# A change to a kernel

A Trainium2 kernel in raw Bass. Each change is traced through the code before it is run; then its result is given, and at the end why.

## The inputs

From the reference program:

~~~python
D_MODEL = 1024
BATCH = 1
SEQ = 512
DEPTH = 2
NORM_EPS = 1e-6
D_FF = 2816
D_MIX = D_MODEL
MLA_HEADS = 8
MLA_NOPE_DIM = 64
MLA_ROPE_DIM = 32
MLA_V_DIM = 64
MLA_QK_DIM = MLA_NOPE_DIM + MLA_ROPE_DIM
MLA_Q_RANK = 256
MLA_KV_RANK = 128
MLA_WIDTH = MLA_HEADS * MLA_V_DIM
ROPE_THETA = 10000.0
Q_BLOCK = 128
CONV_WIDTH = D_MIX // 4
CONV_KERNEL = 31
HY_WIDTH = D_MIX - MLA_WIDTH - CONV_WIDTH
HY_ORDER = 2
HY_SHORT_KERNEL = 3
HY_EMB_DIM = 33
HY_FILTER_DIM = 64
HY_FAST_DECAY_PCT = 0.3
HY_SLOW_DECAY_PCT = 1.5
HY_DECAY_TARGET = 1e-2
HY_FILTER_OUT = HY_ORDER * 2 * HY_WIDTH
IN_MLA_Q = MLA_Q_RANK
IN_MLA_KV = MLA_KV_RANK
IN_MLA_KPE = MLA_ROPE_DIM
IN_CONV = 2 * CONV_WIDTH
IN_HY = (HY_ORDER + 1) * HY_WIDTH
OFF_Q = 0
OFF_KV = OFF_Q + IN_MLA_Q
OFF_KPE = OFF_KV + IN_MLA_KV
OFF_CONV = OFF_KPE + IN_MLA_KPE
OFF_HY = OFF_CONV + IN_CONV
IN_COLS = OFF_HY + IN_HY
DEPTH_2 = 1
MEM_LEN = 256
HEAD_DIM = 64
NSA_HEADS = 16
NSA_KV_GROUPS = 4
CMP_LEN = 32
CMP_STRIDE = 16
def setup_inputs(seed=0):
    out = dict(first_inputs(seed))
    for name, value in second_inputs(seed + 1).items():
        if name != "x":
            out[name + "_2"] = value
    return out
def setup_inputs(seed=0):
    import zlib
    import numpy as np
    out = dict(_drawn_inputs(seed))
    spreads = {}
    factors = {'conv_ln_b': 2.895,
     'hy_filt_freq': 5.54,
     'g_mix_2': 3.128,
     'cmp_pos_k_2': 64.0,
     'cmp_pos_v_2': 64.0,
     'b_rg_a_2': 33.855,
     'b_rg_i_2': 8.0,
     'g_mem_2': 8.0,
     'g_mlp_2': 10.204,
     'g_final_2': 8.065,
     'conv_b_2': 3.632}
    for name, (base, spread) in spreads.items():
        noise = np.random.default_rng([zlib.crc32(name.encode()), seed]).standard_normal(out[name].shape)
        drawn = base * np.exp(spread * noise) if base else spread * noise
        out[name] = __import__('jax').numpy.asarray(drawn.astype(out[name].dtype))
    for name, factor in factors.items():
        out[name] = (out[name] * factor).astype(out[name].dtype)
    return out
~~~

## The kernel

This version passes the check below. Parts that the changes do not touch are left out, as marked.

~~~python
import itertools
import math
from contextlib import ExitStack
import numpy as np
import concourse.bass as bass
from concourse import mybir
F32 = mybir.dt.float32
F32R = mybir.dt.float32r
I32 = mybir.dt.int32
ALU = mybir.AluOpType
ACT = mybir.ActivationFunctionType
AX = mybir.AxisListType
P = 128
T = 512
# ... lines 15 to 19 left out
DEPTH = 2
# ... lines 21 to 24 left out
TAPS = 31
# ... lines 26 to 34 left out
XHEADS = 4
PARTS2 = (12, 12, 8)
BLOCKS2 = (("gm2", 8), ("k", 4), ("q", 8), ("v", 4), ("g", 1), ("c", 4), ("gm0", 8))
BESIDE = [b for p in range(8) for b in [("gm0", p)] + ([("q", p + 1)] if p < 7 else []) + [("gm2", p)]]
STEPS1 = ((8, 8, 8), (12, 8))
W_IN = (0, 2, 1, 3) + tuple(range(4, 14))
CHUNKS = [c for p in range(8) for c in ((4, 8, 8, 4) if p < 7 else (4, 8, 4, 0))]
FIRST = [sum(CHUNKS[0:s]) for s in range(len(CHUNKS) + 1)]
RING = 4
SPLIT = 2
PIECES = 4
SLOT = 12 * P
MAGIC = 1.5 * 2.0 ** 23
TWO_PI = (6.28125, 1.93500518798828125e-3, 3.0199159819567e-7)
NEG = -1e30
FLOOR = -1e29
LAYER_COLS = [("g_ffn1", 8), ("g_mix", 8), ("g_q", 2), ("g_kv", 1), ("conv_w", 2 * TAPS), ("conv_b", 2),
              ("ln_g", 2), ("ln_b", 2), ("short_w", 18), ("short_b", 6), ("fb", 3), ("freq", 1),
              ("hy_d", 4), ("g_out", 8), ("g_ffn2", 8)]
# ... lines 54 to 59 stand in the diff
        for name, n in LAYER_COLS:
            places[name, layer] = at
            at += n
    for name, n in LAST_COLS:
        places[name] = at
        at += n
    return places, at
def stream():
    first = {8: 0, 10: 0, 12: 0}
    out = []
    def add(k, n):
        out.append((k, first[k], n))
        first[k] += n
    def ffn(parts, per):
        for part in parts:
            add(8, per * part)
            add(part, 8)
    for _ in range(DEPTH):
        ffn(PARTS, 2)
# ... lines 79 to 86 left out
    for name, count in BLOCKS2:
        at[name] = first[8]
        first[8] += count
# ... lines 90 to 100 left out
    before = FIRST[s - 1] if s else 0
# ... lines 102 to 104 left out
class Walk:
    def __init__(self):
        self.n = self.m = self.aux = self.sq = self.norm = self.full = self.split = 0
        self.tables = self.hid = self.rope = self.unit = self.part = self.item = self.vec = self.act = self.loads = self.sums = self.gate = 0
# ... lines 109 to 121 left out
def build(nc, d):
# ... lines 123 to 125 left out
    with ctx:
# ... lines 127 to 129 left out
        K1 = 1024
        KB2 = T * 4
        X_AT, U_AT, RING_AT = 0, 16 * K1, 48 * K1
        H_AT = 96 * K1
# ... lines 134 to 157 left out
        mx, nb, sums, e0, ri = (place(name, [P, 8, 8], F32, at + 1536 + 256 * k)
                                for k, name in enumerate(("mx", "nb", "sums", "e0", "ri")))
        weighed, inverse = mx[:, 0, :], nb[:, 0, :]
        mxc, sumc, ric, floors = (place(name, [P, 8], F32, at + 1536 + 5 * 256 + 32 * k)
                                  for k, name in enumerate(("mxc", "sumc", "ric", "floors")))
        assert at + 1536 + 5 * 256 + 4 * 32 <= 175 * K1
        R_AT = 175 * K1
        def mid(name, shape, at, dt=F32):
            return place(name, shape, dt, at)
        hm_q = mid("hm_q", [P, 4, T], H_AT)
        a_in = mid("a_in", [P, 2, T], R_AT + 8 * K1)
        g_sig = mid("g_sig", [P, 2, T], R_AT + 12 * K1)
        y_mla = mid("y_mla", [P, 4, T], R_AT + 8 * K1)
        tails = place("tails", [P, 8, SLOT], F32, RING_AT)[:, :, KC * P:SLOT]
        hy, y_conv = tails[:, 0:6, :], tails[:, 6:8, :]
        PADW = T + TAPS - 1
        conv_pad = mid("conv_pad", [P, 2, PADW], H_AT + 8 * K1)
        f_w4 = mid("f_w4", [HYF, 1024], R_AT)
        decay = [mid(f"decay{i}", [P, T], R_AT + (4 + 10 * i) * K1) for i in range(2)]
        f_h = [mid(f"f_h{i}", [HYF, T], R_AT + (6 + 2 * i) * K1) for i in range(2)]
        f_n = mid("f_n", [P, T], R_AT + 10 * K1)
        f_a = mid("f_a", [P, T], R_AT + 12 * K1)
        f_sum = mid("f_sum", [P, 2, 2, HYC], R_AT + 8 * K1)
        f_front = mid("f_front", [P, 2, HYC], R_AT + 12 * K1)
        f_z = mid("f_z", [EMB, T], R_AT + 16 * K1)
        f_w1 = mid("f_w1", [EMB, HYF], R_AT + 18 * K1)
        f_w23 = mid("f_w23", [HYF, 2, HYF], R_AT + 18 * K1 + 256)
        fsum = mid("fsum", [P, TB, 2, HYC], R_AT + 16 * K1)
        fdif = mid("fdif", [P, TB, 2, HYC], R_AT + 24 * K1)
        dft = mid("dft", [P, 2, 2, 2, T // 2], R_AT)
        spec = mid("spec", [P, 2, 2, 2, 2, HYC], R_AT + 16 * K1)
        odds = [mid(f"odds{i}", [P, T], H_AT + 12 * K1 + 512 + 2 * i * K1) for i in range(2)]
        idft = mid("idft", [P, 2, 2, T], U_AT + 8 * K1)
        idft0 = [mid(f"idft0{j}", [P, 2, T], TMP_AT + (4 + 5 * j) * KB2) for j in range(2)]
        v_tok = mid("v_tok", [P, TB, HYC], H_AT + 24 * K1)
        v_pm = mid("v_pm", [P, 2, 2, HYC], H_AT + 28 * K1)
        y_pm = mid("y_pm", [P, 2, 2, HYC], H_AT + 32 * K1)
        prod = mid("prod", [P, 2, 2, HYC], H_AT + 16 * K1 + 512)
        y_spec = mid("y_spec", [P, 2, 2, 2, HYC], H_AT + 40 * K1)
        odds1 = [odds[0], mid("odds_last", [P, T], R_AT + 14 * K1)]
        v_tok1 = mid("v_tok1", [P, TB, HYC], U_AT + 28 * K1)
        v_pm1 = mid("v_pm1", [P, 2, 2, HYC], U_AT + 16 * K1)
        prod1 = mid("prod1", [P, 2, 2, HYC], U_AT + 20 * K1)
        y_spec1 = mid("y_spec1", [P, 2, 2, 2, HYC], U_AT + 24 * K1)
        y_pm1 = hy[:, 0:2, :].rearrange("p s (h c) -> p s h c", h=2)
        HYENA = ((odds, v_tok, v_pm, prod, y_pm, y_spec), (odds1, v_tok1, v_pm1, prod1, y_pm1, y_spec1))
        qn, kvn = hm_q[:, 0:2, :], hm_q[:, 2:3, :]
        q_all = mid("q_all", [P, HEADS, T], H_AT + 16 * K1)
        k_all = mid("k_all", [P, HEADS, T], H_AT + 32 * K1)
        v_all = mid("v_all", [P, TB, T], U_AT)
# ... lines 208 to 213 stand in the diff
        w_ra = mid("w_ra", [P, 2, KC, P], H_AT)
        xc = [mid(f"xc{i}", [P, T], H_AT + (8 + 2 * i) * K1) for i in range(2)]
        kx = mid("kx", [P, 2, MEM], H_AT + 12 * K1)
        vx = mid("vx", [P, 2, MEM], H_AT + 14 * K1)
        rs, sqt, gm1, rw, ra, rh = (mid(name, [P, T], H_AT + (16 + 2 * i) * K1)
                                    for i, name in enumerate(("rs", "sqt", "gm1", "rw", "ra", "rh")))
        lamt = mid("lamt", [P, 8, KC], H_AT + 28 * K1)
        mem_t = mid("mem_t", [P, KC, MEM], R_AT + 20 * K1)
        mem_sq = mid("mem_sq", [P, KC, MEM], H_AT + 29 * K1)
        mem_hi = mid("mem_hi", [P, KC, MEM], H_AT + 29 * K1, F32R)
        mem_lo = mid("mem_lo", [P, KC, MEM], H_AT + 37 * K1, F32R)
        qx = mid("qx", [P, 2, T], R_AT + 16 * K1)
        ox = mid("ox", [P, 2, T], R_AT + 28 * K1)
        w_xo = mid("w_xo", [P, 2, D], R_AT + 20 * K1)
        gm2 = sg[1]
        prob_x = [mid(f"prob_x{i}", [P, MEM], TMP_AT + 4 * KB2 + i * MEM * 4) for i in range(6)]
        ptx = [mid(f"ptx{i}", [P, 4, P], H_AT + (40 + 2 * i) * K1) for i in range(2)]
        q2 = mid("q2", [P, KC, T], H_AT)
# ... lines 232 to 235 left out
        c_blk = mid("c_blk", [P, 16, GROUPS, NCMP], R_AT + 20 * K1)
# ... lines 237 to 262 left out
        def sem(name):
            return ctx.enter_context(nc.semaphore(name))
# ... lines 265 to 281 left out
        dve_link = sem("dve_link")
        vec_ready = sem("vec_ready")
# ... lines 284 to 295 left out
        mem_squared = sem("mem_squared")
        mem_scaled = sem("mem_scaled")
        mem_high = sem("mem_high")
        mem_low = sem("mem_low")
        x_full = sem("x_full")
        x_max = sem("x_max")
        x_exp = sem("x_exp")
        x_norm = sem("x_norm")
        x_turned = sem("x_turned")
        x_taken = sem("x_taken")
        x_values = sem("x_values")
        x_out = sem("x_out")
        c_less = sem("c_less")
        c_exp = sem("c_exp")
        c_norm = sem("c_norm")
        c_turned = sem("c_turned")
        c_taken = sem("c_taken")
        o_taken = sem("o_taken")
        consts_in = sem("consts_in")
# ... lines 315 to 320 stand in the diff
        f_prod = sem("f_prod")
        turn_done = sem("turn_done")
        turn_taken = sem("turn_taken")
        fwd_done = sem("fwd_done")
        odd_taken = sem("odd_taken")
        even_taken = sem("even_taken")
        first_tables_in = sem("first_tables_in")
        back_done = sem("back_done")
        rope_turned = sem("rope_turned")
        rope_taken = sem("rope_taken")
        rope_put = sem("rope_put")
        f_angle = sem("f_angle")
        f_sine = sem("f_sine")
        f_folded = sem("f_folded")
        f_total = sem("f_total")
        dft_in = sem("dft_in")
        spec_full = sem("spec_full")
        spec_odd = sem("spec_odd")
        spec_taken = sem("spec_taken")
# ... lines 340 to 344 left out
        def col(name, layer, k, rows=P):
            c = places[(name, layer) if layer is not None else name] + k
            return cols[0:rows, c:c + 1]
# ... lines 348 to 401 left out
        def _(sp):
# ... lines 403 to 406 left out
            for k, first, count in plan:
# ... lines 408 to 410 left out
                    if i is not None or n + j >= RING:
                        sp.wait_ge(w_split, at_turn(n + j - RING + 1, RING, i))
                    index = first + j if i is None else i * RING + (first + j)
                    block_ = src[bass.ds(index, 1)].rearrange("o p f -> (o p) f")
                    sp.dma_start(w_raw[slot][:, 0:k * P], block_).then_inc(w_loaded[slot], 16)
                if count % RING:
                    for j in range(count):
                        load(j)
                else:
                    for j in range(RING):
                        load(j)
                    with sp.Fori(1, count // RING) as i:
                        for j in range(RING):
                            load(j, i)
                n += count
            for c in range(KC):
                sp.wait_ge(out_ready, c + 1)
                sp.dma_start(d["out"][:, c, :], out_t[:, c, :]).then_inc(out_written, 16)
# ... lines 429 to 435 stand in the diff
                    raw = w_raw[m % RING][:, 0:k * P]
                    hi = w_hi[m % SPLIT][:, 0:k * P]
                    lo = w_lo[m % SPLIT][:, 0:k * P]
                    pool.wait_ge(w_loaded[m % RING], at_turn(16 * (m // RING + 1), 16, i))
                    if i is not None:
                        pool.sem_inc(pool_tick, 1)
                    if i is not None or m >= SPLIT:
                        pool.wait_ge(gemm_done, at_turn(m - SPLIT + 1, RING, i))
                        if i is not None:
                            pool.sem_inc(pool_tick, 1)
                    pool.tensor_scalar(hi, raw, 1.0, 1.0, ALU.mult, ALU.mult).then_inc(w_hi_ready, 1)
                    pool.wait_ge(w_hi_ready, at_turn(m + 1, RING, i))
                    size = k * P // PIECES
                    for q in range(PIECES):
                        part = slice(q * size, q * size + size)
                        ins = pool.tensor_tensor(lo[:, part], raw[:, part], hi[:, part].bitcast(F32), ALU.subtract)
                    ins.then_inc(w_split, 1)
                if count % RING:
                    for j in range(count):
                        split(j)
# ... lines 456 to 461 stand in the diff
                n += count
        @block.tensor
        def _(pe):
            w = Walk()
            def open_bank(m, i=None):
                if i is not None or m >= 4:
                    pe.wait_ge(taken[m % 4], at_turn(m // 4, 1, i))
                return ring[m % 4]
            def multiply(n, out, k, rhs_hi, rhs_lo, i=None, ready=None, order=None):
                pe.wait_ge(w_split, at_turn(n + 1, RING, i))
                hi, lo = weights(n, k)
                for s, c in enumerate(order or range(k)):
                    if ready is not None:
                        ready(s)
                    pe.matmul(out, hi[:, c, :], rhs_hi(c), start=(s == 0), stop=False)
                    pe.matmul(out, hi[:, c, :], rhs_lo(c), start=False, stop=False)
                    mm = pe.matmul(out, lo[:, c, :], rhs_hi(c), start=False, stop=(s == k - 1))
                mm.then_inc(gemm_done, 1)
# ... lines 480 to 507 left out
            def looped(count, body):
                for j in range(4):
                    body(j, None)
                with pe.Fori(1, count // 4) as i:
                    for j in range(4):
                        body(j, i)
                w.n += count
                w.m += count
            def ffn(parts, per, steps=None, layer=0):
                at = 0
                for p, part in enumerate(parts):
# ... lines 519 to 522 left out
                    for count in steps[p] if steps else (per * part,):
                        looped(count, up)
# ... lines 525 to 536 left out
            def filter_products(layer, at):
# ... lines 538 to 546 left out
                elif at >= 4:
# ... lines 548 to 568 left out
            def attention(units, beside_slot):
# ... lines 570 to 572 left out
                for s in range(len(units) + VALUES):
# ... lines 574 to 593 left out
                    if s >= VALUES and (s - VALUES) % 2 == 1:
# ... lines 595 to 599 left out
                        for b in range(nb_):
                            for c in range(nc_):
                                last = b == nb_ - 1 and c == nc_ - 1
                                for u, k in both:
                                    mm = pe.matmul(product[w.item % 2][u["rows"], P * u["i"]:P * u["i"] + P],
                                                   u["v"][b][c], u["pt"][k % 4][:, b, c, :],
                                                   start=(b == 0 and c == 0), stop=last, skip_group_check=True)
                                    if last:
# ... lines 608 to 614 left out
            def pairs(units):
# ... lines 616 to 620 left out
                at, turns = 0, 0
# ... lines 622 to 626 left out
                for s in range(steps + 2):
                    now = [(units[2 * s + e], u0 + 2 * s + e) for e in range(2)] if s < steps else []
                    last = [(units[2 * s - 2 + e], u0 + 2 * s - 2 + e) for e in range(2)] if 1 <= s <= steps else []
# ... lines 630 to 642 left out
                    if now:
                        pe.wait_ge(exp_done, p0 + parts_of(units, 2 * s))
                        pe.wait_ge(rope_done, w.rope)
                        for b in range(2):
                            for e, (u, _) in enumerate(now):
# ... lines 648 to 671 left out
                    first = last and last[0][0]["i"] == 0
                    groups = last[0][0]["i"] + 1 if last else 0
                    gaps = groups + 1 + (1 if first else 0)
                    gap = iter(range(gaps))
                    project(next(gap), gaps)
                    if first:
                        pe.wait_ge(c_norm, last[0][0]["head"] // 2 + 1)
                        pe.wait_ge(g_taken, turns)
# ... lines 680 to 684 left out
                        pe.wait_ge(c_taken, last[0][0]["head"] // 2 + 1)
                    for g in range(groups):
                        pe.wait_ge(g_taken, turns)
                        for x_ in range(4 * g, 4 * g + 4):
                            part, c = divmod(x_, groups)
                            e, b = divmod(part, 2)
                            u, k = last[e]
# ... lines 692 to 695 left out
                        turns += 1
# ... lines 697 to 711 left out
                    if last:
                        if first:
                            pe.wait_ge(o_taken, w.item)
                            g = last[0][0]["head"] // (HEADS2 // GROUPS)
# ... lines 716 to 718 left out
                        pe.wait_ge(g_taken, turns)
                        for b in range(2):
                            for c in range(groups):
                                end = b == 1 and c == groups - 1
                                for e, (u, k) in enumerate(last):
# ... lines 724 to 728 left out
                        if last[1][0]["closes"]:
# ... lines 730 to 741 left out
            def mixer(layer):
# ... lines 743 to 753 left out
                v0 = w.vec
# ... lines 755 to 758 left out
                def turn(o):
# ... lines 760 to 763 left out
                    else:
                        pe.wait_ge(vec_ready, v0 + 4)
# ... lines 766 to 771 left out
                def forward(o, j):
# ... lines 773 to 775 left out
                    elif o == 1:
# ... lines 777 to 794 left out
                for at_, k in enumerate(W_IN[0:11]):
                    project_in(k)
                    if at_ == 2:
# ... lines 798 to 809 left out
                for j in range(2):
                    pe.wait_ge(vec_ready, v0 + j + 1)
# ... lines 812 to 818 left out
                for g, (a, m) in enumerate(at["rope q"]):
# ... lines 820 to 831 left out
                for t, (a, m) in enumerate(at["v"]):
# ... lines 833 to 844 left out
                for g, m in enumerate(at["turned q"]):
# ... lines 846 to 848 left out
                def sums_of_squares(out, tiles=2, first=True, last=True):
                    for c in range(tiles):
                        pe.wait_ge(sq_ready, w.sq + 1)
                        pe.matmul(out[:, :], ones[:, :], sq[w.sq % 2][:, :], start=(first and c == 0),
                                  stop=(last and c == tiles - 1), skip_group_check=True).then_inc(sq_used, 1)
                        w.sq += 1
                    if last:
                        w.norm += 1
                def beside_slot(s):
                    if s in (2, 3, 4, 5):
                        c, j = divmod(s - 2, 2)
                        if s == 2:
                            pe.wait_ge(tables_in, 16 * (layer + 1))
                        mm = back(1, c, j, banks[3 + 2 * c])
                        if j == 1:
                            mm.then_inc(back_done, 1)
                    elif s == 7:
                        pe.wait_ge(act_ready, w.act + 6)
                    elif s == 12:
# ... lines 868 to 874 stand in the diff
                    elif s == 20:
# ... lines 876 to 882 stand in the diff
                        sums_of_squares(banks[3])
                    elif s == 33:
                        sums_of_squares(banks[5], 1, first=False, last=False)
                pe.wait_ge(odd_taken, 4 * layer + 4)
                pe.wait_ge(even_taken, 4 * layer + 4)
                pe.wait_ge(vec_ready, v0 + 7)
# ... lines 889 to 895 stand in the diff
                def half(j, begin, end):
                    n = w.n + j
                    if begin == 0:
                        pe.wait_ge(w_split, n + 1)
                        halves[j] = open_bank(w.m + j)
                    hi, lo = weights(n, KC)
                    for i in range(begin, end):
                        if j == 0:
                            u_arrives(i)
                        c, out = late[i], halves[j][:, :]
                        pe.matmul(out, hi[:, c, :], u_hi[:, c, :], start=(i == 0), stop=False, skip_group_check=True)
                        pe.matmul(out, hi[:, c, :], u_lo[:, c, :], start=False, stop=False, skip_group_check=True)
                        mm = pe.matmul(out, lo[:, c, :], u_hi[:, c, :], start=False, stop=(i == KC - 1),
                                       skip_group_check=True)
                    if end == KC:
                        mm.then_inc(gemm_done, 1)
                for j in range(2):
                    half(j, 0, 2)
                sums_of_squares(banks[5], 1, first=False)
# ... lines 915 to 929 left out
            pe.wait_ge(vec_ready, 1)
            w.vec += 1
            w.loads += 2
            for layer in range(DEPTH):
                norm_x()
                ffn(PARTS, 2, STEPS1, layer)
                if layer == 0:
                    w.vec += 2
# ... lines 938 to 944 left out
            w.vec += 1
# ... lines 946 to 964 left out
            w.vec += KC
# ... lines 966 to 972 left out
            for k in range(2):
# ... lines 974 to 977 left out
                for tc in range(2):
                    for c in range(KC):
                        for q, (a_, b_) in enumerate(((mem_hi, hi), (mem_lo, hi), (mem_hi, lo))):
# ... lines 981 to 985 left out
            def cross(k):
                if k < 8:
                    hp, i = divmod(k, TB)
                    if k == 0:
                        for m in range(kx_ready - 5, kx_ready + 1):
                            wait_taken(pe, m)
                        pe.wait_ge(vec_ready, w.vec)
# ... lines 993 to 1020 left out
            for side in range(2):
# ... lines 1022 to 1033 left out
                w.vec += 1
                pe.wait_ge(vec_ready, w.vec)
# ... lines 1036 to 1104 left out
        def _(act):
# ... lines 1106 to 1118 left out
            def norm(srcs, dim, ready, highs=None, size=T, between=None, m=None):
                for c, s in enumerate(srcs):
# ... lines 1121 to 1131 left out
                take(std[:, 0:size], ring[m % 4][:, 0:size], m, ACT.Sqrt, scale=1.0 / dim, bias=col("eps", None, 0))
# ... lines 1133 to 1138 left out
            def norm_x(ready, scaled_later=False, split=True, over_operands=False):
# ... lines 1140 to 1155 left out
                take(std[:, :], ring[m % 4][:, :], m, ACT.Sqrt, scale=1.0 / D, bias=col("eps", None, 0))
# ... lines 1157 to 1159 left out
                elif not scaled_later:
# ... lines 1161 to 1166 left out
            def looped(count, per, body):
                body(None)
                with act.Fori(1, count // per) as i:
                    body(i)
            def ffn(parts, per, steps=None, layer=0):
                at = 0
                for p, part in enumerate(parts):
# ... lines 1174 to 1191 left out
                    for count in steps[p] if steps else (per * part,):
                        looped(count, 4, turn)
                        w.n += count
                        w.m += count
                        w.hid += count // per
                        first += count // per
# ... lines 1198 to 1219 left out
            def filter_sines(layer, at):
                if at == 0 and layer == 0:
# ... lines 1222 to 1224 left out
                    for k, (table, angle) in enumerate(((sinq, f_a), (cosq, f_n))):
                        act.wait_ge(vec_ready, w.vec + k + 1)
# ... lines 1227 to 1229 left out
                    w.vec += 2
                    w.act += 2
                elif 1 <= at < 4:
# ... lines 1233 to 1235 left out
                elif at == 4:
# ... lines 1237 to 1239 left out
                elif at == 5:
# ... lines 1241 to 1279 left out
            def pairs(units):
# ... lines 1281 to 1283 left out
                turns = turns_before = 0
                for s in range(steps + 2):
# ... lines 1286 to 1290 left out
                    for b in ended:
# ... lines 1292 to 1299 left out
                        elif kind == "gm2":
# ... lines 1301 to 1315 left out
                    for e in range(2):
                        for g in range((groups + 1) // 2 * e, (groups + 1) // 2 if e == 0 else groups):
                            act.wait_ge(g_turned, turns + 1)
# ... lines 1319 to 1321 left out
                            turns += 1
# ... lines 1323 to 1337 left out
                    turns_before = turns
# ... lines 1339 to 1343 left out
            def mixer(layer):
# ... lines 1345 to 1349 left out
                v0 = w.vec
                for k in W_IN[0:8]:
# ... lines 1352 to 1355 left out
                    elif k >= 4:
# ... lines 1357 to 1396 left out
                for name, dim, used in (("norm q", QRANK, 1), ("norm kv", KVRANK, 0)):
# ... lines 1398 to 1400 left out
                    take(std[:, :], ring[m % 4][:, :], m, ACT.Sqrt, scale=1.0 / dim, bias=col("eps", None, 0))
                    w.norm += 1
                w.full += 3
                for g, (a, m) in enumerate(at["rope q"]):
# ... lines 1405 to 1409 left out
                for t, (a, m) in enumerate(at["v"]):
# ... lines 1411 to 1417 left out
                def deviation(src, used, dim):
                    act.wait_ge(sq_used, used)
                    act.wait_ge(rinv_ready, w.norm)
                    act.activation(std[:, :], src, ACT.Sqrt, scale=1.0 / dim, bias=col("eps", None, 0)).then_inc(root_in, 1)
                    w.norm += 1
                def high(c, src, full_at):
                    act.wait_ge(u_full, full_at)
                    act.activation(u_hi[:, c, :], src, ACT.Copy).then_inc(u_hi_ready, 1)
                i0, sq0 = w.item, w.sq
                def squared_tile(t):
                    act.wait_ge(o_taken, i0 + t + 1)
                    square(y_mla[:, t, :])
                def beside_slot(s):
                    if s < 6:
                        h = s + 2
                        act.wait_ge(rope_put, 3 * layer + 3)
                        act.activation(q_all[NOPE:QK, h, :], htmp[h // 4][ROPE * (h % 4):ROPE * (h % 4) + ROPE, :],
                                       ACT.Copy).then_inc(act_ready, 1)
                    elif s in (8, 10):
                        act.wait_ge(vec_ready, v0 + 8 + (s - 8) // 2)
                        square(hy[:, 4 + (s - 8) // 2, :])
# ... lines 1439 to 1445 stand in the diff
                    elif s in (22, 23):
                        act.wait_ge(back_done, 2 * (layer + 1))
                        high(s - 16, hy[:, s - 18, :], w.full + s - 21)
# ... lines 1449 to 1455 stand in the diff
                        for t in range(2):
                            act.wait_ge(act_ready, w.act + 7 + t)
                            square(y_conv[:, t, :])
                    elif s == 31:
                        squared_tile(2)
                    elif s == 32:
                        deviation(banks[3][:, :], sq0 + 8, CONVC)
                attention(mla_units(), beside_slot)
                squared_tile(3)
                for t in range(2):
# ... lines 1466 to 1472 stand in the diff
                    to_high(u_hi[:, c, :])
                w.n += 8
                w.m += 8
            act.dma_start(rot[:, :], d["rot1"]).then_inc(small_in, 16)
            act.dma_start(cosq[0:QK, :].bitcast(I32), d["positions"]).then_inc(small_in, 16)
            w.loads += 2
            load_filter(0)
            act.wait_ge(consts_in, 16 * 3)
            w.vec += 1
            for layer in range(DEPTH):
                if layer:
                    load_filter(layer)
                norm_x((lambda c: None) if layer == 0 else x_updated, scaled_later=True)
                ffn(PARTS, 2, STEPS1, layer)
                mixer(layer)
                norm_x(x_updated, scaled_later=True, over_operands=True)
                ffn(PARTS, 2)
            norm_x(x_updated, split=False)
# ... lines 1491 to 1499 left out
            w.vec += 1
            v0 = w.vec
            for t in range(KC):
# ... lines 1503 to 1505 left out
                if t >= 2:
                    act.wait_ge(vec_ready, v0 + t - 1)
# ... lines 1508 to 1510 left out
                if t >= 1:
                    act.wait_ge(vec_ready, v0 + t)
                take(gm1[:, :], ring[m % 4][:, :], m, ACT.Sigmoid)
                for k, (dst, b) in enumerate(((rs, "b_a"), (isg, "b_i"))):
                    a, m = w.small()
                    small_done(a)
                    take(dst[:, :], ring[m % 4][:, :], m, ACT.Sigmoid, bias=col(b, None, t))
# ... lines 1518 to 1531 left out
                elif t == 3:
                    act.wait_ge(mem_in, 16)
                    act.activation(mem_sq[:, :, :], mem_t[:, :, :], ACT.Square).then_inc(mem_squared, 1)
                elif t == 4:
                    a, m = w.small()
                    small_done(a)
                    take(std[:, 0:MEM], ring[m % 4][:, 0:MEM], m, ACT.Sqrt, scale=1.0 / D, bias=col("eps", None, 0))
                elif t == 6:
                    act.wait_ge(mem_scaled, 1)
                    act.activation(mem_hi[:, :, :], mem_t[:, :, :], ACT.Copy).then_inc(mem_high, 1)
            w.vec += KC
            act.wait_ge(vec_ready, w.vec)
# ... lines 1544 to 1574 left out
            for side in range(2):
                if side == 1:
                    act.wait_ge(vec_ready, w.vec)
# ... lines 1578 to 1587 left out
                w.vec += 1
# ... lines 1589 to 1656 left out
        def _(dve):
# ... lines 1658 to 1669 left out
            def arrived(ins):
                w.vec += 1
                return ins.then_inc(vec_ready, 1)
            def norm(srcs, gains, outs=None, lows=None, highs=None, size=T, signal=None, gathered=False, m=None,
# ... lines 1674 to 1688 left out
                count = len(srcs)
                for c in range(count + 1):
                    if c < count:
# ... lines 1692 to 1703 left out
                w.full += count
                if outs is None:
                    w.split += count
            def x_tiles():
                return [x[:, c, :] for c in range(KC)]
            def norm_x(name, layer, gathered=True):
                norm(x_tiles(), lambda c: col(name, layer, c), lows=[u_lo[:, c, :] for c in range(KC)],
# ... lines 1711 to 1763 left out
            def looped(turns, body):
                body(None)
                with dve.Fori(1, turns) as i:
# ... lines 1767 to 1779 left out
            def ffn(parts, per, gains=None, steps=None, layer=0):
                at = 0
                for p, part in enumerate(parts):
# ... lines 1783 to 1815 left out
                    for count in steps[p] if steps else (per * part,):
                        looped(count // 4, turn)
                        w.n += count
                        w.m += count
                        w.hid += count // per
                        first += count // per
                        if per == 2:
                            w.gate += count // per
# ... lines 1824 to 1843 left out
            def filter_angles(layer, at):
                if at == 0 and layer == 0:
# ... lines 1846 to 1848 left out
                    link(dve.tensor_scalar(ang, ang, col("invf", None, 0, QK), None, ALU.mult))
                    reduce_angle(ang, n_)
                    arrived(clamp_angle(ang))
                    dve.wait_ge(vec_ready, w.vec)
# ... lines 1853 to 1855 left out
                elif 1 <= at < 4:
# ... lines 1857 to 1860 left out
                    elif layer == 0:
                        dve.wait_ge(act_ready, w.act)
                    dve.wait_ge(f_prod, 7 * layer + l + 1)
                    link(dve.tensor_scalar(arg, banks[4 + l % 2][0:HYF, :], col("fb", layer, l, HYF),
                                           col("freq", layer, 0, HYF), ALU.add, ALU.mult))
                    reduce_angle(arg, n_)
                    clamp_angle(arg).then_inc(f_angle, 1)
                elif at >= 4:
                    for t in (2 * (at - 4), 2 * (at - 4) + 1):
# ... lines 1870 to 1877 left out
                        for b, half in enumerate((f_front[:, :, :], rear)):
# ... lines 1879 to 1892 left out
            def rotate(raw, outs, cos, sin, rows, cols_, m_raw, temps=sq, mark=None):
# ... lines 1894 to 1905 left out
                for k, (out, r0) in enumerate(outs):
# ... lines 1907 to 1942 left out
            def pairs(units, take_tile):
# ... lines 1944 to 1949 left out
                for s in range(steps + 2):
# ... lines 1951 to 2011 left out
                    for e in range(2 if s < steps else 0):
                        u, k = units[2 * s + e], u0 + 2 * s + e
                        j, n = k % 8, u["n"]
                        dve.wait_ge(exp_done, p0 + parts_of(units, 2 * s + e + 1))
                        link(dve.scalar_tensor_tensor(sums[:, j, 1:2], e0[:, j, 0:1], col("npad", None, u["i"]),
                                                      sums[:, j, 1:2], ALU.mult, ALU.add))
                        link(dve.reciprocal(ri[:, j, 0:2], sums[:, j, 0:2]))
                        for b in range(2):
                            keep = u["keep"][k % 4][b][:, 0:n]
                            dve.tensor_scalar(keep, keep, ri[:, j, b:b + 1], u["gate"][:, b:b + 1], ALU.mult,
                                              ALU.mult).then_inc(p_norm, 1)
                w.unit += len(units)
                w.part += parts_of(units, len(units))
            def mixer(layer):
                def c(name, k, rows=P):
                    return col(name, layer, k, rows)
                a_sum, m_sum = w.small()
                norm_x("g_mix", layer)
                small_done(a_sum)
                link(dve.tensor_tensor(weighed[:, 0:4], ring[m_sum % 4][:, 0:4],
                                       cols[:, places["hy_d", layer]:places["hy_d", layer] + 4], ALU.mult))
# ... lines 2033 to 2042 stand in the diff
                        dve.wait_ge(dve_link, last[t])
                        if tap == 0:
                            ins = dve.tensor_scalar(acc, src, c("conv_w", TAPS * t), c("conv_b", t), ALU.mult, ALU.add)
                        else:
                            ins = dve.scalar_tensor_tensor(acc, src, c("conv_w", TAPS * t + tap), acc,
                                                           ALU.mult, ALU.add)
                        if tap < TAPS - 1:
                            last[t] = step(ins)
                        else:
                            arrived(ins)
                def take_spectrum(part):
                    dve.wait_ge(spec_full, 8 * layer + 4 * part + 4)
                    for j in range(2):
                        dve.wait_ge(spec_odd, 4 * layer + 2 * part + j + 1)
                        even, odd = (v.rearrange("p (o c) -> p o c", o=2) for v in (banks[5 + 2 * j][:, :], odds[j][:, :]))
                        step(dve.tensor_tensor(spec[:, part, :, j, 0, :], even, odd, ALU.add))
                        dve.tensor_tensor(spec[:, part, :, j, 1, :], even, odd, ALU.subtract).then_inc(spec_taken, 1)
                def shorten(k):
# ... lines 2061 to 2069 left out
                def through(o, j):
# ... lines 2071 to 2075 left out
                    dve.wait_ge(vec_ready, w.vec)
# ... lines 2077 to 2088 left out
                def gated(o, ch):
                    dve.wait_ge(vec_ready, w.vec)
# ... lines 2091 to 2124 left out
                def padded(t):
                    wait_taken(dve, at["in", 2 + t][1])
                    wait_taken(dve, at["in", t][1])
                    last[t] = step(dve.tensor_tensor(conv_pad[:, t, TAPS // 2:TAPS // 2 + T], a_in[:, t, :],
                                                     g_sig[:, t, :], ALU.mult))
                for t in range(2):
# ... lines 2131 to 2133 left out
                    if t == 0:
                        take_spectrum(0)
                        step(dve.memset(conv_pad[:, :, 0:TAPS // 2], 0.0))
                        step(dve.memset(conv_pad[:, :, PADW - TAPS // 2:PADW], 0.0))
                        padded(0)
                        convolve(4)
                    else:
                        convolve(10)
                padded(1)
                take_spectrum(1)
                convolve(22)
                for k in range(8, 11):
                    shorten(k)
                    convolve(3)
# ... lines 2148 to 2167 left out
                dve.wait_ge(rope_put, 3 * layer + 2)
                for h in range(2):
                    ins = dve.tensor_copy(q_all[NOPE:QK, h, :], htmp[0][ROPE * h:ROPE * h + ROPE, :])
                arrived(ins)
                def scaled(tile, gain):
                    return dve.scalar_tensor_tensor(tile, tile, gain, rinv[:, :], ALU.mult, ALU.mult)
                def inverted(i, quarter):
                    part = slice(P * quarter, P * quarter + P)
                    if quarter == 0:
                        dve.wait_ge(root_in, 4 * layer + i)
                        dve.wait_ge(u_full, w.full)
                        dve.wait_ge(vec_ready, w.vec)
                    ins = dve.reciprocal(rinv[:, part], std[:, part])
                    if quarter == 3:
                        ins.then_inc(rinv_ready, 1)
                        w.norm += 1
                def low(c, src):
                    dve.wait_ge(u_hi_ready, w.split + 1)
                    dve.tensor_tensor(u_lo[:, c, :], src, u_hi[:, c, :].bitcast(F32),
# ... lines 2187 to 2198 stand in the diff
                        dve.wait_ge(mean_done, layer + 1)
                        for t in range(2):
                            arrived(dve.scalar_tensor_tensor(y_conv[:, t, :], banks[5][:, :], -1.0 / CONVC,
                                                             y_conv[:, t, :], ALU.mult, ALU.add))
                    elif s in (19, 20):
                        dve.wait_ge(rinv_ready, w.norm)
                        scaled(hy[:, s - 15, :], c("g_out", s - 13)).then_inc(u_full, 1)
                        w.full += 1
                    elif s in (22, 23, 24, 25):
                        inverted(2, s - 22)
                    elif s in (26, 27):
                        dve.wait_ge(rinv_ready, w.norm)
                        arrived(scaled(y_conv[:, s - 26, :], c("ln_g", s - 26)))
                    elif s in (28, 29):
                        low(s - 22, hy[:, s - 24, :])
                    elif s in (33, 34, 35, 36):
                        inverted(3, s - 33)
                attention(mla_units(), lambda tile, src: dve.tensor_copy(y_mla[:, tile, :], src), beside_slot)
                assert next(taps, None) is None
# ... lines 2218 to 2221 left out
                for t in range(2):
                    scaled(y_conv[:, t, :], c("g_out", 4 + t)).then_inc(u_full, 1)
                w.full += 2
                for t in range(2):
                    low(4 + t, y_conv[:, t, :])
# ... lines 2227 to 2229 left out
                pass_over_x(1.0, lambda k: col("g_ffn2", layer, k), over_operands=True)
# ... lines 2231 to 2233 left out
            pass_over_x(None, lambda k: col("g_ffn1", 0, k))
            for layer in range(DEPTH):
                ffn(PARTS, 2, None, STEPS1, layer)
                mixer(layer)
                ffn(PARTS, 2, (lambda k: col("g_ffn1", layer + 1, k)) if layer < DEPTH - 1 else None)
            norm(x_tiles(), lambda c: col("g_final1", None, c), outs=x_tiles(), gathered=True)
# ... lines 2240 to 2257 left out
            w.vec += 1
            dve.sem_inc(vec_ready, 1)
            n0, m0, v0 = w.n, w.m, w.vec
            def mark(t):
                return m0 + 5 * t + (1 if t > 4 else 0)
            def causal_conv(t):
                m = mark(t)
                dve.wait_ge(gemm_done, n0 + 3 * t + 1)
                src, acc = ring[m % 4], xc[t % 2]
                link(dve.tensor_scalar(acc[:, :], src[:, :], col("conv_w2", None, 4 * t + 3),
                                       col("conv_b2", None, t), ALU.mult, ALU.add))
                for k in (2, 1):
                    link(dve.scalar_tensor_tensor(acc[:, 3 - k:T], src[:, 0:T - 3 + k], col("conv_w2", None, 4 * t + k),
                                                  acc[:, 3 - k:T], ALU.mult, ALU.add))
                dve.scalar_tensor_tensor(acc[:, 3:T], src[:, 0:T - 3], col("conv_w2", None, 4 * t),
                                         acc[:, 3:T], ALU.mult, ALU.add).then_inc(taken[m % 4], 1)
            causal_conv(0)
            for t in range(KC):
# ... lines 2276 to 2297 left out
                if t in (4, 5):
                    for c in range(4 * (t - 4), 4 * (t - 4) + 4):
                        ins = dve.scalar_tensor_tensor(mem_t[:, c, :], mem_t[:, c, :], col("g_mem", None, c),
# ... lines 2301 to 2338 left out
            def shifted(side, half):
                for i in range(8 * half, 8 * half + 8):
                    ins = dve.tensor_scalar(c_blk[:, i, :, :], c_dup[:, :, 2 * i:2 * i + 16 * (NCMP - 1) + 1:16],
                                            col(("pos_k", "pos_v")[side], None, i), None, ALU.add)
# ... lines 2343 to 2388 left out
            pass_over_x(1.0, lambda k: col("g_mlp", None, k), over_operands=True)
            ffn(PARTS2, 1)
            norm(x_tiles(), lambda c: col("g_final2", None, c), outs=[out_t[:, c, :] for c in range(KC)],
# ... lines 2392 to 2450 left out
def layout(a):
# ... lines 2452 to 2462 left out
    for i in range(DEPTH):
# ... lines 2464 to 2493 left out
    for i in range(DEPTH):
        conv = a["conv_dw_w"][i].reshape(TAPS, 2, P).transpose(2, 1, 0).reshape(P, 2 * TAPS)
# ... lines 2496 to 2520 left out
    k["w_qb"] = a["mla_w_qb"].reshape(DEPTH, 2, P, HEADS * QK).transpose(0, 2, 1, 3)
    k["w_kvb"] = a["mla_w_kvb"].reshape(DEPTH, P, HEADS, 2, VDIM).transpose(0, 1, 3, 2, 4).reshape(DEPTH, P, 2, T)
    ra = np.zeros((P, 2, KC, P), f)
    for j, name in enumerate(("w_rg_a_2", "w_rg_i_2")):
# ... lines 2525 to 2546 left out
~~~

## The check

Each version is built for the chip and then run in the instruction-level simulator with its race detector on. The run must end, and the outputs must be finite and agree with the reference within bounds. A version can fail by a data race, a semaphore race, a deadlock, NaN or inf, wrong values, a read of memory that it has not written, or a refusal by the build. The simulator fills memory that was never written with NaN and refuses most reads of bytes that still belong to an earlier tile.

## Change 1, to the kernel above

~~~diff
--- before.py
+++ after.py
@@ -54,6 +54,9 @@
 LAST_COLS = [("g_final1", 8), ("g_mix2", 8), ("conv_w2", 32), ("conv_b2", 8), ("b_a", 8), ("b_i", 8),
              ("lam", 8), ("g_mem", 8), ("g_mlp", 8), ("g_final2", 8), ("pos_k", 16), ("pos_v", 16),
              ("eps", 1), ("npad", 4), ("padfloor", 4), ("invf", 1)]
+POOL_AT = 23
+TURNS = [(t, tap) for t in range(2) for tap in range(14)] + [(t, tap) for tap in range(14, POOL_AT) for t in range(2)] \
+    + [(0, tap) for tap in range(POOL_AT, TAPS)]
 def column_places():
     at, places = 0, {}
     for layer in range(DEPTH):
@@ -208,6 +211,7 @@
         w_qn = mid("w_qn", [P, 2, HEADS * NOPE], R_AT + 8 * K1)
         w_qr = mid("w_qr", [P, 2, HEADS * ROPE], R_AT + 12 * K1)
         w_kvb = mid("w_kvb", [P, 2, T], TMP_AT + 7 * KB2)
+        weighted = mid("weighted", [P, T], R_AT + 30 * K1)
         pt = [mid(f"pt{i}", [P, 1, TB, P], R_AT + 2 * i * K1) for i in range(4)]
         y2 = mid("y2", [P, KC, T], R_AT)
         gm0 = mid("gm0", [P, 2, T], R_AT + 16 * K1)
@@ -315,6 +319,7 @@
         small_in = sem("small_in")
         tables_in = sem("tables_in")
         mean_done = sem("mean_done")
+        pool_tap = sem("pool_tap")
         root_in = sem("root_in")
         f_in = sem("f_in")
         decay_in = [sem(f"decay_in{i}") for i in range(2)]
@@ -429,7 +434,17 @@
             sp.wait_ge(out_written, 16 * KC)
         @block.gpsimd
         def _(pool):
-            n = 0
+            def taps(layer):
+                pool.wait_ge(vec_ready, 3 + 14 * layer + 7)
+                acc = y_conv[:, 1, :]
+                for i, tap in enumerate(range(POOL_AT, TAPS)):
+                    at_ = 2 * (layer * (TAPS - POOL_AT) + i)
+                    pool.wait_ge(pool_tap, at_)
+                    pool.tensor_scalar(weighted[:, :], conv_pad[:, 1, tap:tap + T], col("conv_w", layer, TAPS + tap), None,
+                                       ALU.mult).then_inc(pool_tap, 1)
+                    pool.wait_ge(pool_tap, at_ + 1)
+                    pool.tensor_tensor(acc, acc, weighted[:, :], ALU.add).then_inc(pool_tap, 1)
+            n = layer = 0
             for k, first, count in plan:
                 def split(j, i=None):
                     m = n + j
@@ -456,6 +471,9 @@
                 else:
                     for j in range(RING):
                         split(j)
+                        if (k, count) == (8, 8) and layer < DEPTH and j == 1:
+                            taps(layer)
+                            layer += 1
                     with pool.Fori(1, count // RING) as i:
                         for j in range(RING):
                             split(j, i)
@@ -868,7 +886,8 @@
                         pe.wait_ge(vec_ready, v0 + 8)
                         sums_of_squares(banks[3])
                     elif s == 15:
-                        pe.wait_ge(vec_ready, v0 + 11)
+                        pe.wait_ge(vec_ready, v0 + 10)
+                        pe.wait_ge(pool_tap, 2 * (TAPS - POOL_AT) * (layer + 1))
                         for t in range(2):
                             mm = pe.matmul(banks[5][:, :], ones[:, :], y_conv[:, t, :], start=(t == 0), stop=(t == 1))
                         mm.then_inc(mean_done, 1)
@@ -876,7 +895,7 @@
                         pe.wait_ge(root_in, 4 * layer + 1)
                         sums_of_squares(banks[3])
                     elif s == 26:
-                        pe.wait_ge(vec_ready, v0 + 13)
+                        pe.wait_ge(vec_ready, v0 + 12)
                         sums_of_squares(banks[5], last=False)
                     elif s == 31:
                         pe.wait_ge(root_in, 4 * layer + 2)
@@ -889,7 +908,7 @@
                 attention(mla_units(), beside_slot)
                 w.full += 8
                 w.act += 8
-                w.vec += 15
+                w.vec += 14
                 w.split += 8
                 late = (6, 7, 4, 5, 0, 1, 2, 3)
                 halves = {}
@@ -1439,7 +1458,7 @@
                     elif s == 13:
                         deviation(banks[3][:, :], sq0 + 2, HYC)
                     elif s in (17, 18):
-                        act.wait_ge(vec_ready, v0 + 12 + s - 17)
+                        act.wait_ge(vec_ready, v0 + 11 + s - 17)
                         square(y_conv[:, s - 17, :])
                     elif s == 21:
                         deviation(banks[3][:, :], sq0 + 4, CONVC)
@@ -1449,7 +1468,7 @@
                     elif s in (24, 25):
                         squared_tile(s - 24)
                     elif s in (27, 28):
-                        act.wait_ge(vec_ready, v0 + 14 + s - 27)
+                        act.wait_ge(vec_ready, v0 + 13 + s - 27)
                         act.activation(y_conv[:, s - 27, :], y_conv[:, s - 27, :], ACT.Silu,
                                        bias=col("ln_b", layer, s - 27)).then_inc(act_ready, 1)
                     elif s == 29:
@@ -1466,7 +1485,7 @@
                     high(4 + t, y_conv[:, t, :], w.full + 3 + t)
                 deviation(banks[5][:, :], w.sq, 512)
                 w.full += 4
-                w.vec += 15
+                w.vec += 14
                 w.act += 8
                 w.split += 4
                 for c in range(4):
@@ -2033,10 +2052,7 @@
                 dve.reciprocal(inverse[:, 0:4], ring[m_sum % 4][:, 0:4]).then_inc(taken[m_sum % 4], 1)
                 at = mixer_banks(w)
                 v0 = w.vec
-                turns = [(0, tap) for tap in range(14)]
-                turns += [(1, tap) for tap in range(14)]
-                turns += [(t, tap) for tap in range(14, TAPS) for t in range(2)]
-                taps, last = iter(turns), [0, 0]
+                taps, last = iter(TURNS), [0, 0]
                 def convolve(count):
                     for t, tap in itertools.islice(taps, count):
                         src, acc = conv_pad[:, t, tap:tap + T], y_conv[:, t, :]
@@ -2187,12 +2203,10 @@
                                       ALU.subtract).then_inc(u_ready, 1)
                     w.split += 1
                 def beside_slot(s):
-                    if s < 5:
-                        convolve(2)
+                    if s < 5 or s in (7, 9, 10, 11):
+                        convolve(1)
                     elif s in (6, 8):
                         gated(1, (s - 6) // 2)
-                    elif s in (5, 7, 9, 10, 11, 12, 13):
-                        convolve(1)
                     elif s in (14, 15, 17, 18):
                         inverted(1, (14, 15, 17, 18).index(s))
                     elif s == 16:
~~~

### Trace

1. Hunks in order.
- Adds `POOL_AT = 23` and `TURNS`, the DVE tap order without tile 1's taps 23 to 30.
- Adds `weighted` [P, T] fp32 at `R_AT + 30 * K1`.
- Adds semaphore `pool_tap`.
- Adds GpSimd `taps(layer)`: waits on `vec_ready`, reads `conv_pad[:, 1]` and `cols`, writes `weighted`, updates `y_conv[:, 1, :]`.
- Calls `taps` after `split(1)` in the first two plan entries with `(k, count) == (8, 8)`.
- PE slot 15: `v0 + 10` plus a `pool_tap` wait; slot 26: `v0 + 12`; `w.vec += 14`.
- ACT slots 17, 18, 27, 28: waits lowered by one; `w.vec += 14`.
- DVE: iterates `TURNS`; `beside_slot` convolves once at s < 5 and at 7, 9, 10, 11.

2. Tap count. The old list has 62 taps, 17 of them in attention (5 × 2 + 7), so 45 ran before: 4 + 10 + 22 + 9. `TURNS` has 28 + 18 + 8 = 54, and the new attention takes 5 + 4 = 9. With 45 + 9 = 54, `assert next(taps, None) is None` holds.

3. Which taps fall in attention? Indices 0 to 27 are taps 0 to 13 of tiles 0 and 1. Index 28 + 2(tap − 14) + t follows, so index 44 is (0, 22) and index 45 is (1, 22). Indices 46 to 53 are (0, 23) to (0, 30). The 45 early taps are indices 0 to 44. Index 45 is therefore issued at `beside_slot(0)`: DVE reads and writes `y_conv[:, 1, :]` inside attention. It ends in `last[t] = step(ins)`, since 22 < 30, and gives no `vec_ready` increment.

4. `vec_ready` counts. Before the layers `w.vec` gains 1, then 2 in layer 0, so v0 = 3; layer 1 has v0 = 3 + 14 = 17. The Pool wait `3 + 14 * layer + 7` is 10 and 24, that is v0 + 7. In the old code `gated` at s = 6, 8 gave +8, +9 (ACT waits `v0 + 8 + (s - 8) // 2`), the two final taps +10, +11, s = 16 +12, +13, s = 26, 27 +14, +15. So +7 is the last arrival before attention, the `arrived(ins)` after `dve.tensor_copy(q_all[NOPE:QK, h, :], ...)`; PE waits for the same `v0 + 7` just before `attention`. The new sequence: +8, +9 gated, +10 tap (0, 30) at s = 11, +11, +12 at s = 16, +13, +14 at s = 26, 27. Each lowered constant matches, and the total is 14.

5. Where does Pool run `taps`? In `STEPS1` the 8s are loop steps on the compute engines, while the plan entries are `add(8, per * part)` and `add(part, 8)`. ACT's `(w.n += 8)` at the mixer's end and `late` with KC = 8 chunks show an output projection of 8 blocks with k = 8. `PARTS` and the mixer's `add` lines are left out, so it is not shown that this is the first (8, 8) entry. With `STEPS1` summing to 24 and 20 at per = 2, the parts are 12 and 10, giving (8, 24), (12, 8), (8, 20), (10, 8): none is (8, 8). `W_IN` has 14 blocks. The output projection fits as the first match.

6. Deadlock? `split(0)` and `split(1)` of that entry wait on `gemm_done` m − 1, the last input projections, done before attention. `taps` then waits for `vec_ready` ≥ 10, reached before attention. PE at s = 15 waits for `pool_tap` ≥ 2 × 8 × 1 = 16; Pool gives two increments per tap over 8 taps, 16 in layer 0 and 32 in layer 1. `split(2)` waits on the first output gemm, after attention and after `taps`. No cycle forms.

7. Chain inside `taps`. Layer 0, i = 0: wait 0, multiply gives 1, wait 1, add gives 2. i = 1: wait 2, then 3, 4. i = 7: wait 14, then 15, 16. Layer 1 starts at `at_` = 16. Every Pool instruction waits for the one before, so `weighted` is written before it is read, and rewritten only after the add completes. One engine increments the semaphore in a strict chain, so each wait has a single meeting increment.

8. Is Pool's first add ordered after DVE's tap (1, 22)? Pool's only wait on DVE is `pool.wait_ge(vec_ready, 3 + 14 * layer + 7)`, met by the `q_all` copy. Tap (1, 22) is issued later than that copy, at attention slot 0, and signals only `dve_link`. Pool never waits on `dve_link`. DVE never waits on `pool_tap`; before the tap it waits only `dve.wait_ge(dve_link, last[t])`, its own tap (1, 21). So `dve.scalar_tensor_tensor(acc, src, ..., acc, ...)` and `pool.tensor_tensor(acc, acc, weighted[:, :], ALU.add)` both read and write `y_conv[:, 1, :]` with no semaphore between them in either direction. The Trainium skill, page "Trainium Architecture — The Big Picture", states that engines run independently and synchronize only through semaphores, and that unsynchronized access to the same memory is a hazard. An indirect order through `w_loaded` or `gemm_done` does not help: the `gemm_done` waits concern blocks finished before attention, and the loads behind `w_loaded` wait only for `w_split`. The shared port lock on the Trainium skill page "SBUF — State Buffer" makes one instruction block the other but fixes no order and is no semaphore edge. This is a write-write race on every schedule.

9. Remaining reads. `conv_pad[:, 1]` is written by `padded(1)` and the memsets well before the +7 arrival, and DVE taps on tile 1 read it after waiting on `last[1]`. Columns reach 30 + 512 = 542 = `PADW`. `col("conv_w", layer, TAPS + tap)` is 54 to 61 of 62 columns, the same index as DVE's `TAPS * t + tap`.

10. Space of `weighted`: R_AT + 30 KiB to R_AT + 32 KiB, 205 to 207 KiB, which ends where `spec`, `fdif` and `ox` already end. It overlays `spec[:, 1, 1, 1, ...]`, the last 2 KiB. The reader `through(1, j)` is left out; PE's `back(1, ...)` at s = 2 to 5 and `v0 + 7` suggest it precedes attention, but its ordering is not shown.

11. Operands. All `taps` operands are SBUF fp32 on 128 partitions, and none is PSUM. `tails` slot 7 occupies the ring columns from `KC * P` upward, which the k = 8 splits (`0:k * P`) leave untouched. The s = 16 DVE update of tile 1 waits on `mean_done`, which follows PE's `pool_tap` wait, so the later accesses are ordered behind Pool.

12. Weighing. Counts, semaphore values and space agree, and no deadlock appears. The certain fault is step 8: tap (1, 22) on DVE at attention slot 0 against Pool's first add to `y_conv[:, 1, :]` in layer 0. The possible overlap of `weighted` with `spec` would be of the same kind. Wrong values could follow from a lost update, but the detector should report the race first.

Verdict before the run: it fails with a data race (chance of passing: 5 in 100).

### Result

The version failed with a data race.

~~~text
RaceCondition: Single-core race (core 0)
READ(tails_92) without proper synchronization with prior op WRITE(tails_92) which is Pool instruction #387, but this READ is only synchronized with Pool instructions through #375.
Prior Instruction I-1802 :  PL TensorTensor wait:S[pool_tap]>=1 out=[dt.float32@tails_92_set+11776:[[12288, 128], [1, 512]]] in=[dt.float32@tails_92_set+11776:[[12288, 128], [1, 512]], dt.float32@weighted_131_set:[[512, 128], [1, 512]]] op=AluOpType.add  update:S[pool_tap]++1
Current Instruction I-21281 : DVE TensorScalarPtr wait:S[dve_link]>=111 out=[dt.float32@tails_92_set+11776:[[12288, 128], [1, 512]]] in=[dt.float32@conv_pad_93_set+564:[[1084, 128], [1, 512]], dt.float32@cols_75_set+72:[[416, 128], [1, 1]], dt.float32@tails_92_set+11776:[[12288, 128], [1, 512]]] op0=AluOpType.mult reverse0=False op1=AluOpType.add reverse1=False apply_transpose=False is_tensor_scalar_addr=False is_scalar_tensor_tensor=True is_tensor_tensor_scan=False negate_second_output=False  update:S[dve_link]++1
~~~

## Trying a fix

Step 8 found it: I-21281 is DVE tap (1, 22), as `conv_pad` offset 564 = 542 + 22 shows; I-1802 is Pool's first add. Both touch `tails_92` at 11776, `y_conv[:, 1, :]`. Tile 1's taps must precede v0 + 7; exchanging the tiles in `TURNS` does that without changing any count.

~~~diff
--- before.py
+++ after.py
@@ -56,5 +56,5 @@
              ("eps", 1), ("npad", 4), ("padfloor", 4), ("invf", 1)]
 POOL_AT = 23
-TURNS = [(t, tap) for t in range(2) for tap in range(14)] + [(t, tap) for tap in range(14, POOL_AT) for t in range(2)] \
+TURNS = [(t, tap) for t in range(2) for tap in range(14)] + [(t, tap) for tap in range(14, POOL_AT) for t in (1, 0)] \
     + [(0, tap) for tap in range(POOL_AT, TAPS)]
 def column_places():
~~~

Index 44 becomes (1, 22), the last early tap, and index 45 becomes (0, 22). The copy that gives v0 + 7 follows (1, 22) on DVE, so Pool's wait covers it. DVE next touches tile 1 at s = 16, behind `pool_tap` and `mean_done`. The 54 taps and the `vec_ready` counts stay. The remaining risk is a hidden race on `weighted` over `spec`, whose last readers are left out, though they likely precede attention. Chance of passing: 87 in 100.

The patched version passed the check.

The passing run confirms that tap (1, 22) is now ordered before Pool's first add and that the detector accepts `weighted` over `spec`; the patched version was not run on a chip. The patch cures the fault and gives up no part of the change.

"must precede v0 + 7" holds for DVE's taps of tile 1 only, and only while Pool waits on that count. That the last readers of `spec` precede attention was a guess at left-out lines.

## Why change 1 failed

The rule, from the Trainium skill, "Trainium Architecture — The Big Picture": engines synchronize only through semaphores, and unsynchronized access to shared memory is a real hazard. Before the change DVE alone accumulated into this tile, chained by `dve.wait_ge(dve_link, last[t])`. A chip could lose one addend (not run); the shared port lock may serialize the two, but it does not order their writes.

The trace in hindsight. Steps 3 and 8 hold and decide the case. Step 5 rested on left-out `PARTS` and plan lines; Pool's add meeting the slot-0 tap fits its placement of `taps`. Step 8's list of DVE waits passed over DVE's left-out `attention` body; the message confirms that nothing orders the tap after Pool's add. Step 10's doubt, `weighted` over the end of `spec`, rested on the left-out `through`. The patched version keeps that overlap and the detector accepted it, which settles the simulator only.

To carry over. When the tail of an accumulation chain moves from one engine to another, index the first engine's remaining work list by hand and confirm that each of its updates of the shared tile either comes before the increment the second engine waits for, or itself waits for the second engine's last update, as the DVE update at s = 16 does through `mean_done`.
